# A change to a kernel

A Trainium2 kernel in raw Bass. Each change is traced through the code before it is run; then its result is given, and at the end why.

## The inputs

From the reference program:

~~~python
D_MODEL = 1024
BATCH = 1
SEQ = 1024
DEPTH = 1
DEC_BATCH = 8
DEC_SEQ = 4
PAST_LEN = 1024
PAGE_SIZE = 128
MIX_WIDTH = D_MODEL
ATTN_WIDTH = MIX_WIDTH // 2
CONV_WIDTH = MIX_WIDTH - ATTN_WIDTH
N_HEADS = 4
N_SUB = 2 * N_HEADS
HEAD_DIM = ATTN_WIDTH // N_SUB
CONV_K = 3
ROPE_THETA = 10000.0
Q_BLOCK = 128
PROJ_COLS = 3 * ATTN_WIDTH + 3 * CONV_WIDTH
N_GROUPS = 4
EXP_PER_GROUP = 8
N_EXPERTS = N_GROUPS * EXP_PER_GROUP
TOP_K_EXP = 2
D_EXPERT = D_MODEL // 4
NORM_EPS = 1e-6
SUBLN_EPS = 1e-5
kernel_name = 'hymba_diffattn_shortconv_hmoe_adaln_step'
~~~

The reference program's inputs, by name, type and shape:

~~~text
x_prompt: float32 [1, 1024, 1024]
x_sample: float32 [8, 4, 1024]
cache_k: float32 [1, 80, 128, 8, 64]
cache_v: float32 [1, 80, 128, 4, 128]
state_conv: float32 [1, 8, 2, 512]
page_table: int32 [8, 8]
c_prompt: float32 [1, 1024]
c_sample: float32 [8, 1024]
w_ada: float32 [1, 1024, 6144]
b_ada: float32 [1, 6144]
ln_mix: float32 [1, 1024]
w_in: float32 [1, 1024, 3072]
lam_q1: float32 [1, 64]
lam_k1: float32 [1, 64]
lam_q2: float32 [1, 64]
lam_k2: float32 [1, 64]
subln_g: float32 [1, 128]
w_conv: float32 [1, 3, 512]
w_out: float32 [1, 1024, 1024]
ln_ffn: float32 [1, 1024]
w_router_grp: float32 [1, 1024, 4]
b_router_grp: float32 [1, 4]
w_router_exp: float32 [1, 1024, 32]
b_router_exp: float32 [1, 32]
w_gate: float32 [1, 32, 1024, 256]
w_up: float32 [1, 32, 1024, 256]
w_down: float32 [1, 32, 256, 1024]
ln_final: float32 [1024]
~~~

## The kernel

This version passes the check below. Parts that the changes do not touch are left out, as marked.

~~~python
from contextlib import ExitStack
import concourse.bass as bass
import numpy as np
from concourse import mybir
F32 = mybir.dt.float32
F32R = mybir.dt.float32r
I32 = mybir.dt.int32
ALU = mybir.AluOpType
ACT = mybir.ActivationFunctionType
AX_X = mybir.AxisListType.X
P = 128
D = 1024
DC = D // P
SEQ = 1024
NSEQ, LNEW = 8, 4
NSAMP = NSEQ * LNEW
NT = SEQ // P + 1
# ... lines 18 to 22 left out
NE = NG * EPG
# ... lines 24 to 26 left out
MAXS = (2 * TOK // HT + NE + 1) // 2
TCOLS = MAXS + 2
# ... lines 29 to 84 left out
def build(nc, consts, x_prompt, x_sample, cache_k, cache_v, state_conv, page_table, c_prompt, c_sample,
# ... lines 86 to 107 left out
    with ExitStack() as ctx:
        K = 1024
        def at(name, off_bytes, shape, dt=F32):
            return nc.alloc_sbuf_tensor_at(name, shape, dt, offset=BASE + off_bytes)
        BASE = -(-nc.sbuf_base // 64) * 64
        psum = ctx.enter_context(nc.psum_tensor("psum", [P, 8, 512], F32))
        def sem(name):
            return ctx.enter_context(nc.semaphore(name))
        O_AB, O_X, O_W, O_H, O_VKQ, O_MA = 8 * K, 24 * K, 60 * K, 108 * K, 141 * K, 189 * K
# ... lines 117 to 120 left out
        def C(name, rows=P):
            a, b = _C[name]
            return cst[0:rows, a:b]
        ident = C("ident")
        rope = C("rope").rearrange("p (t c) -> p t c", t=NT)
        shift_p = at("shift_p", O_AB, [P, D]); scale_p = at("scale_p", O_AB + 4 * K, [P, D])
        shift_s = at("shift_s", O_AB + 8 * K, [P, D]); scale_s = at("scale_s", O_AB + 12 * K, [P, D])
        WADA = (O_MA, O_MA + 8 * K, O_H + 9 * K, O_H + 17 * K, O_H + 25 * K, O_VKQ + 34 * K)
# ... lines 129 to 132 left out
        cond = at("cond", O_H, [NSEQ + 1, D]); cth = at("cth", O_H + 4 * K, [NSEQ + 1, D])
        condT = at("condT", O_H + 8 * K, [P, DC, NSEQ + 1])
        mod = at("mod", O_VKQ, [NSEQ + 1, 6 * D])
        lnm = at("lnm", O_VKQ + 24 * K, [NSEQ + 1, D]); lnf = at("lnf", O_VKQ + 28 * K, [NSEQ + 1, D])
        lamv = at("lamv", O_VKQ + 32 * K, [P, 4, HD]); gsub = small[:, 96:224]
        wqkv = at("wqkv", O_W, [P, DC, 3 * AW])
        hT = at("hT", O_H, [P, DC, TOK])
        xin = [at(f"xin{i}", O_X + 4 * K * i, [P, D]) for i in range(3)]
        hrow = [at(f"hrow{i}", O_X + 12 * K + 4 * K * i, [P, D]) for i in range(2)]
        qrow = [at(f"qrow{i}", O_X + 20 * K + 2 * K * i, [P, AW]) for i in range(2)]
        krow = [at(f"krow{i}", O_X + 24 * K + 2 * K * i, [P, AW]) for i in range(2)]
        ropet = at("ropet", O_X + 28 * K, [P, AW]); junk = at("junk", O_X + 30 * K, [P, D])
        vs_row = at("vs_row", O_X + 34 * K, [P, AW])
        v_sb = at("v_sb", O_VKQ, [P, NT - 1, AW])
        kT = at("kT", O_VKQ + 16 * K, [P, HEADS, SEQ]); qT = at("qT", O_VKQ + 32 * K, [P, HEADS, SEQ])
        wcv = [at("wcv0", O_MA, [P, DC, 3, P]), at("wcv1", O_W + 12 * K, [P, DC, 3, P])]
        cg_sb = at("cg_sb", O_W + 24 * K, [P, TB]); bg_sb = at("bg_sb", O_W + 25 * K + 512, [P, TOK])
        mixC = at("mixC", O_W + 31 * K + 512, [P, 4, TOK])
# ... lines 151 to 155 left out
        pexp = at("pexp", O_H, [P, 2, SEQ])
        pexp2 = at("pexp2", O_H + 8 * K, [P, 2, SEQ])
        adiff = at("adiff", O_H + 16 * K, [P, SEQ])
        adT = at("adT", O_H + 20 * K, [P, SEQ // P, P])
# ... lines 160 to 162 left out
        mixA = at("mixA", O_MA, [P, 4, TOK])
        kseq = [at(f"kseq{i}", O_W + 8 * K * i, [P, 4, AW]) for i in range(3)]
        vseq = [at(f"vseq{i}", O_X + 16 * K * i, [P, PAGES, AW]) for i in range(2)]
        vnew = [at("vnew0", O_W + 28 * K + 512, [LNEW, AW]), at("vnew1", O_X + 32 * K, [LNEW, AW])]
        qbd = at("qbd", O_W + 24 * K, [P, NSEQ, 4, 32])
# ... lines 168 to 175 left out
        pt_sb = at("pt_sb", O_W + 28 * K, [1, NSEQ * PAGES], I32)
        wout = at("wout", O_VKQ, [P, DC, D])
        woutL = at("woutL", O_VKQ, [P, DC, D])
        woutH = [at("woutH0", O_VKQ + 36 * K, [P, 3, D]), at("woutH1", O_W + 8 * K, [P, DC - 3, D])]
        mixH = [at(f"mixH{i}", O_H + (20 + 4 * i) * K, [P, DC // 2, P]) for i in range(3)]
        mixL = [at(f"mixL{i}", o, [P, DC // 2, P]) for i, o in enumerate((O_H + 22 * K, O_H + 26 * K, O_W + 28 * K))]
        wrt = at("wrt", O_VKQ + 32 * K, [P, DC, NG + NE]); brt = at("brt", O_VKQ + 33 * K + 256, [P, NG + NE])
        logit = at("logit", O_VKQ + 33 * K + 512, [P, NT, NG + NE])
        gate_ap = at("gate_ap", O_W, [P, D]); gate_as = at("gate_as", O_W + 4 * K, [P, D])
        x1 = at("x1", O_X, [P, NT, D])
        h2row = [at(f"h2row{i}", O_H + 4 * K * i, [P, D]) for i in range(2)]
        h2T = [at(f"h2T{i}", O_H + 8 * K + 4 * K * i, [P, DC, P]) for i in range(2)]
        ojunk = at("ojunk", O_H + 16 * K, [P, D])
        otmp = at("otmp", O_H + 31 * K, [P, 512])
# ... lines 190 to 201 stand in the diff
        gidx = at("gidx", O_MA + 1024, [P, 1], I32)
        sidx = at("sidx", O_MA + 1088, [P, 1], I32)
        xg = at("xg", O_R + 21 * K, [P, D])
        xT = at("xT", O_R + 25 * K, [P, DC, P])
        th = at("th", O_R + 29 * K, [P, FE])
        gated = at("gated", O_R + 30 * K, [P, FE])
        hid = at("hid", O_R + 31 * K, [P, FE])
        hidT = at("hidT", O_R + 32 * K, [P, FC, P])
# ... lines 210 to 218 stand in the diff
        ratio = small[:, 30:31]
        r1s = [small[:, 32:36], small[:, 89:93]]
        hss, hrs, hsc = small[:, 36:40], small[:, 40:44], small[:, 44:48]
        lsum = small[:, 48:52]
        dmx, dl, dr = small[:, 52:57], small[:, 57:60], small[:, 60:64]
        sgn = small[:, 64:65]
        ss2, rs2 = small[:, 66:75], small[:, 75:84]
        R, off = {}, 0
        for name, n in (("ohs", NT * NE), ("oh1", NT * NE), ("oh2", NT * NE), ("el", NT * NE), ("ta", NT * NE), ("tb", NT * NE),
# ... lines 228 to 230 left out
                        ("lo", 2 * NT), ("hi", 2 * NT), ("pcol", 1)):
# ... lines 232 to 234 left out
        INC, MID = HCOLS, HCOLS + NE
        ones = at("ones", O_R + 15 * K, [P, P])
        slot_i = at("slot_i", O_R + 14 * K + 256, [P, 2 * NT], I32)
        slot_lo = at("slot_lo", O_R + 14 * K, [P, 2 * NT], I32)
        slot_hi = at("slot_hi", O_R + 14 * K + 128, [P, 2 * NT], I32)
        halves_i = at("halves_i", O_R + 14 * K + 384, [P, NE], I32)
        names = """const_in cond_in bias_in wada_in0 wada_in1 wada_in2 cond_th cond_act condT_ps condT_sb ada_ps ada_sb gain_done
        mod_out lam_in lam_exp lam_done wqkv_in x_in0 x_in1 x_in2 ssq_done rstd_done h_done hT_ps hT_sb qkv_ps
        q_done k_done v_done qT_ps kT_ps qT_sb kT_sb kv_out0 kv_out1 wcv_in0 wcv_in1 state_in state_ps state_sb_s
        cv_ps gates_sb cu_done conv_done nc_ps nc_sb nc_out ncT_done
        qz_done s_ps mask_done nmax_done exp_done adiff_done adT_ps adT_sb o_ps ssqh_done rstdh_done att_done attT_ps attT_sb
        dscore_ps page_in kseq_in0 kseq_in1 kseq_in2 vseq_in0 vseq_in1 kp_ps kp_sb0 kp_sb1 qbd_done ds_ps dnew_done dmax_done dexp_done pair_done
        da_ps da_sb do_ps osb_done pick_ps oT_sb ssqs_done rstds_done atts_done attsT_ps attsT_sb
        wout_in lead_done rest_done half_used rows_in mix_ps x1_done ssq2_done rstd2_done h2_done h2_out0 h2_out1 h2T_ps h2T_sb lg_ps lg_done
# ... lines 249 to 255 stand in the diff
        def rows(t):
            return P if t < NT - 1 else NSAMP
        def mixT(c, lo, n):
            return (mixA if c < 4 else mixC)[:, c % 4, lo:lo + n]
        MOD = {"shift_a": 0, "scale_a": 1, "gate_a": 2, "shift_f": 3, "scale_f": 4, "gate_f": 5}
        def load_mod(eng, name, dst_p, dst_s, s):
            a = MOD[name] * D
            eng.dma_start(dst_p[:, :], mod_dram[0, a:a + D].partition_broadcast(P)).then_inc(s, 16)
            for i in range(NSEQ):
                eng.dma_start(dst_s[LNEW * i:LNEW * i + LNEW, :],
                              mod_dram[1 + i, a:a + D].partition_broadcast(LNEW)).then_inc(s, 16)
        ROWSEMS = 16 * (1 + NSEQ)
        ADAB = 12
        def expert_steps(eng, step, mid):
            step(0, 0, 2)
            step(1, 1, 2)
            with eng.Fori(0, mid) as m:
                step(m + 2, 2, 2)
            step(mid + 2, 2, 1)
            step(mid + 3, 2, 0)
        def expert_of(eng, half):
            return eng.value_load(plan[0:1, bass.ds(half, 1)], min_val=0, max_val=NE - 1)
        def in_slots(eng, ea, eb, body):
            for hi in range(2):
                with eng.If((((ea >> 1) + (1 - hi)) & 1) > 0):
                    for lo in range(2):
                        with eng.If(((ea + (1 - lo)) & 1) > 0):
                            for far in range(2):
                                with eng.If(((eb - ea + (1 - far)) & 1) > 0):
                                    sa = 2 * hi + lo
# ... lines 286 to 292 left out
        W = S
        @block.sync
        def _(sp):
# ... lines 296 to 298 left out
            for b in range(ADAB):
# ... lines 300 to 303 left out
                if b == 9:
                    sp.wait_ge(W["mod_out"], 16)
                    load_mod(sp, "shift_a", shift_p, shift_s, S["rows_in"])
                    load_mod(sp, "scale_a", scale_p, scale_s, S["rows_in"])
# ... lines 308 to 318 left out
            for t in range(3, NT):
                sp.wait_ge(W["h_done"], t - 2)
                src = x_p[P * t:P * t + P, :] if t < NT - 1 else x_s
                sp.dma_start(xin[t % 3][0:rows(t), :], src).then_inc(S[f"x_in{t % 3}"], 16)
# ... lines 323 to 341 left out
            def load_keys(s):
                for g in range(2):
# ... lines 344 to 346 left out
                    for j in range(4):
                        page = page_of(sp, s, 4 * g + j)
                        sp.dma_start(kseq[n % 3][:, j, :], kc[bass.ds(page, 1)].rearrange("o p c -> p (o c)")).then_inc(S[f"kseq_in{n % 3}"], 16)
# ... lines 350 to 362 left out
            load_mod(sp, "gate_a", gate_ap, gate_as, S["rows_in"])
            sp.wait_ge(W["do_ps"], NSEQ)
            sp.wait_ge(W["pick_ps"], 1)
            load_mod(sp, "shift_f", shift_p, shift_s, S["rows_in"])
            load_mod(sp, "scale_f", scale_p, scale_s, S["rows_in"])
            for t in range(NT):
# ... lines 369 to 371 left out
                sp.dma_start(x1[0:rows(t), t, :], src).then_inc(S["rows_in"], 16)
# ... lines 373 to 384 left out
            load_mod(sp, "gate_f", gate_fp, gate_fs, S["rows_in"])
            sp.dma_start(lnfin[:, :], ln_final.partition_broadcast(P)).then_inc(S["rows_in"], 16)
# ... lines 387 to 393 left out
            mid = sp.value_load(plan[0:1, MID:MID + 1], min_val=NE // 2 - 4, max_val=MAXS - 4)
            for e in range(SLOTS, NE):
# ... lines 396 to 399 left out
                if e > SLOTS:
                    sp.wait_ge(W["y_ps"], steps_before)
                    load_down(e - 1)
                steps_before = steps
            sp.wait_ge(W["y_ps"], steps_before)
            load_down(NE - 1)
            sp.wait_ge(W["y_out"], 16 * mid + 64)
            sp.sem_inc(S["go_on"], 1)
            def load_pair(t):
# ... lines 409 to 420 stand in the diff
                sp.dma_start(dst, fin[t % 2][0:rows(t), :]).then_inc(S[f"fin_out{t % 2}"], 16)
            sp.wait_ge(W["fin_out0"], 16 * 5)
            sp.wait_ge(W["fin_out1"], 16 * 4)
            sp.wait_ge(W["kv_out0"], 32 * 5)
            sp.wait_ge(W["kv_out1"], 32 * 4)
            sp.wait_ge(W["nc_out"], 32)
        def bank(b, n=512, rows_=P):
            return psum[0:rows_, b, 0:n]
        @block.tensor
        def _(pe):
            mm, tr = nc.tensor.matmul, nc.tensor.transpose
            def three_passes(out, xH, xL, wH, wL, chunks, begin=True, end=True):
                parts = ((xH, wH), (xH, wL), (xL, wH))
                for c in range(chunks):
                    for k, (x, w) in enumerate(parts):
                        ins = mm(out, r32(x(c)), r32(w(c)), start=(begin and c == 0 and k == 0), stop=(end and c == chunks - 1 and k == 2))
# ... lines 437 to 454 left out
            def x_transposes(t):
# ... lines 456 to 458 left out
                n = rows(t)
# ... lines 460 to 462 left out
            def qk_transposes(t):
                n = rows(t)
# ... lines 465 to 473 left out
            for t in range(NT):
                n = rows(t)
# ... lines 476 to 478 left out
                for j, name in enumerate(("q", "k", "v")):
                    if t >= 1:
                        pe.wait_ge(W[f"{name}_done"], t)
                    for c in range(DC):
                        last = mm(psum[0:n, 2 + j, :], hT[:, c, P * t:P * t + n], wqkv[:, c, AW * j:AW * j + AW],
# ... lines 484 to 498 left out
            for i in range(4):
                pe.wait_ge(W[f"wcv_in{i % 2}"], 48 * (i // 2 + 1))
                for tb in range(3):
# ... lines 502 to 505 left out
                    for j in (1, 2, 0):
                        for c in range(DC):
                            last = mm(psum[:, 3 * (n % 2) + j, 0:TB], wcv[i % 2][:, c, j, :], hT[:, c, TB * tb:TB * tb + TB],
# ... lines 509 to 592 left out
            def sample_weights_T(s):
                pe.wait_ge(W["pair_done"], s + 1)
                pe.wait_ge(W["dnew_done"], min(s + 2, NSEQ))
                for p in range(PAGES + 1):
                    m = P if p < PAGES else LNEW
                    last = mm(psum[0:m, 7, 16 * p:16 * p + 16], pdec[s % 2][:, P * p:P * p + m], pairs[s % 2][:, :], start=True, stop=True)
                last.then_inc(S["da_ps"], 1)
            def sample_values(s):
# ... lines 601 to 604 left out
                for p in range(PAGES):
                    j = p % 4
                    mm(psum[32 * j:32 * j + 32, 6, :], aTs[s % 2][:, p, :], vseq[s % 2][:, p, :], start=(p < 4), stop=(p >= 4 and j > 0))
                mm(psum[0:32, 6, :], aTs[s % 2][0:LNEW, PAGES, :], vnew[s % 2][:, :], start=False, stop=True).then_inc(S["do_ps"], 1)
# ... lines 609 to 624 left out
            for s in range(NSEQ):
                for h in range(HEADS):
                    a = (NSEQ - 1 - s) * LNEW
                    last = mm(psum[32 * h:32 * h + 32, 5, 0:P], pick[:, h, a:a + NSAMP], osb[s][:, P * h:P * h + P],
                              start=(s == 0), stop=(s == NSEQ - 1))
            last.then_inc(S["pick_ps"], 1)
            def router(t):
                n = rows(t)
# ... lines 633 to 638 left out
            def logits_of(t):
                n = rows(t)
# ... lines 641 to 643 left out
                for c in range(DC):
                    last = mm(psum[0:n, 6, 0:NG + NE], h2T[t % 2][:, c, 0:n], wrt[:, c, :], start=(c == 0), stop=(c == DC - 1))
                last.then_inc(S["lg_ps"], 1)
            pe.wait_ge(W["wout_in"], 16 * 5)
            for t in range(NT):
                n = rows(t)
# ... lines 650 to 677 left out
            pe.wait_ge(W["attsT_sb"], 1)
            pe.wait_ge(W["x1_done"], 2 * NT)
            ohs = R["ohs"]
            mm(psum[:, 0, 0:NT * NE], C("upper"), ohs, start=True, stop=True)
            mm(psum[:, 1, 0:NT * NE], ones[:, :], ohs, start=True, stop=True).then_inc(S["cnt_ps"], 1)
            pe.wait_ge(W["tcols_done"], 1)
# ... lines 684 to 690 stand in the diff
            def gather_transposes():
                for c in range(DC):
                    last = tr(psum[:, c // 4, P * (c % 4):P * (c % 4) + P], xg[:, c:D:DC], ident)
                last.then_inc(S["xgT_ps"], 1)
            def down_products(j, again):
                ea, eb = expert_of(pe, 2 * j), expert_of(pe, 2 * j + 1)
                if again:
                    pe.wait_ge(W["y_done"], j)
                pe.wait_ge(W["hidT_sb"], j + 1)
                def products(sa, sb):
# ... lines 701 to 703 left out
                    for n in range(2):
                        a = slice(512 * n, 512 * n + 512)
                        for c in range(FC):
                            mm(psum[0:HT, 5 + n, :], hidT[:, c, 0:HT], wdn[sa][:, c, a], start=(c == 0), stop=(c == FC - 1))
                            last = mm(psum[HT:P, 5 + n, :], hidT[:, c, HT:P], wdn[sb][:, c, a], start=(c == 0), stop=(c == FC - 1))
                    last.then_inc(S["y_ps"], 1)
                in_slots(pe, ea, eb, products)
            def expert_products(j, before, left):
                ea, eb = expert_of(pe, 2 * j), expert_of(pe, 2 * j + 1)
                pe.wait_ge(W["xT_sb"], j + 1)
                def products(sa, sb):
# ... lines 715 to 717 left out
                    for c in range(DC):
                        for lo, s in ((0, sa), (HT, sb)):
                            last = mm(psum[lo:lo + HT, 2, :].rearrange("p (g n) -> p g n", g=2), xT[:, c, lo:lo + HT],
# ... lines 721 to 726 left out
                if before:
                    down_products(j - 1, before == 2)
# ... lines 729 to 734 left out
            expert_steps(pe, expert_products, mid)
            down_products(mid + 3, True)
# ... lines 737 to 741 left out
        def _(act):
            A = nc.scalar.activation
            steps = [0]
            def link(ins):
                steps[0] += 1
                ins.then_inc(S["act_step"], 1)
                act.wait_ge(S["act_step"], steps[0])
            act.wait_ge(W["cond_in"], 32)
            A(cth[:, :], cond[:, :], ACT.Tanh, scale=0.5).then_inc(S["cond_th"], 1)
            def squares(t):
                n = rows(t)
# ... lines 753 to 756 left out
            def copy_hT(t):
                n = rows(t)
                act.wait_ge(W["hT_ps"], t + 1)
                nc.scalar.copy(hT[:, :, P * t:P * t + n], psum[:, 0:2, :].rearrange("p b (c n) -> p (b c) n", c=4)[:, :, 0:n]).then_inc(S["hT_sb"], 1)
            act.wait_ge(W["condT_ps"], 1)
            for n in range(2 * ADAB):
# ... lines 763 to 769 left out
                nc.scalar.copy(r32(wadaH[n % 3][:, :, :]), wada[n % 6][:, :, :]).then_inc(S["lead_done"], 1)
# ... lines 771 to 776 left out
            for t in range(NT):
# ... lines 778 to 786 left out
                nc.scalar.copy(dst, psum[0:n, 4, :]).then_inc(S["v_done"], 1)
# ... lines 788 to 794 left out
            for i in range(4):
                for tb in range(3):
# ... lines 797 to 800 left out
                    nc.scalar.copy(cg_sb[:, :], psum[:, 3 * (n % 2) + 1, 0:TB]).then_inc(S["gates_sb"], 1)
                    if tb == 0 and i >= 1:
                        act.wait_ge(W["conv_done"], 2 * i)
                    nc.scalar.copy(bg_sb[:, TB * tb:TB * tb + TB], psum[:, 3 * (n % 2), 0:TB]).then_inc(S["gates_sb"], 1)
# ... lines 805 to 822 left out
            def copy_attT(i):
                act.wait_ge(W["attT_ps"], i + 1)
                nc.scalar.copy(mixA[:, :, P * i:P * i + P], psum[:, 6 + i % 2, :].rearrange("p (h n) -> p h n", h=HEADS)).then_inc(S["attT_sb"], 1)
# ... lines 826 to 828 left out
            for w in range(8 * HEADS):
# ... lines 830 to 833 left out
                nc.scalar.copy(adT[:, 0:i + 1, :], psum[:, 4:6, :].rearrange("p b (c n) -> p (b c) n", c=4)[:, 0:i + 1, :]).then_inc(S["adT_sb"], 1)
                if w + 1 < 8 * HEADS:
                    exps(w + 1, 1)
                if w == 2:
                    act.wait_ge(W["nc_ps"], 1)
                    nc.scalar.copy(nc_row[:, :], psum[0:18, 7, :]).then_inc(S["nc_sb"], 1)
# ... lines 840 to 845 left out
            for g in range(2 * NSEQ + 4):
                if g < 2 * NSEQ:
                    if g >= 2:
                        act.wait_ge(W["dscore_ps"], g - 1)
                    for p in (0, 2):
                        n = 4 * g + p
                        act.wait_ge(W["kp_ps"], n + 1)
                        nc.scalar.copy(kTh[g % 2][:, :, P * p:P * p + P], psum[:, 4, :].rearrange("p (c n) -> p c n", c=4)).then_inc(S["kp_sb0"], 1)
# ... lines 854 to 862 left out
                if g >= 5 and g % 2 == 1:
                    s = (g - 5) // 2
                    act.wait_ge(W["do_ps"], s + 1)
                    nc.scalar.copy(osb[s][:, :], psum[:, 6, :]).then_inc(S["osb_done"], 1)
                if g in (9, 11, 13):
                    act.wait_ge(W["wout_in"], 80)
                    c = (g - 9) // 2
                    nc.scalar.copy(r32(lead_of_wout(c)), wout[:, c, :]).then_inc(S["lead_done"], 1)
            for c in range(3, DC):
                nc.scalar.copy(r32(lead_of_wout(c)), wout[:, c, :]).then_inc(S["lead_done"], 1)
            def copy_h2T(t):
                n = rows(t)
# ... lines 875 to 877 left out
                nc.scalar.copy(h2T[t % 2][:, :, 0:n], psum[:, 4:6, :].rearrange("p b (c n) -> p (b c) n", c=4)[:, :, 0:n]).then_inc(S["h2T_sb"], 1)
            def lead_of_mix(m):
                t, half = divmod(m, 2)
                n = rows(t)
# ... lines 882 to 887 left out
                nc.scalar.copy(r32(mixH[m % 3][:, :, 0:n]), src).then_inc(S["lead_done"], 1)
# ... lines 889 to 891 left out
            for h in range(HEADS):
                nc.scalar.copy(orow[:, h, :], psum[32 * h:32 * h + 32, 5, 0:P]).then_inc(S["oT_sb"], 1)
# ... lines 894 to 898 left out
            for t in range(NT):
                n = rows(t)
                if t == 1:
                    act.wait_ge(W["attsT_ps"], 1)
                    nc.scalar.copy(mixA[:, :, SEQ:TOK], psum[:, 7, 0:HEADS * NSAMP].rearrange("p (h n) -> p h n", h=HEADS)).then_inc(S["attsT_sb"], 1)
# ... lines 904 to 912 left out
                A(ojunk[0:n, :], x1[0:n, t, :], ACT.Square, accum_out=ss2[0:n, t:t + 1]).then_inc(S["ssq2_done"], 1)
            copy_h2T(NT - 1)
            act.wait_ge(W["rexp_in"], 1)
            A(R["ge"], R["gs"], ACT.Exp).then_inc(S["rexp_done"], 1)
            act.wait_ge(W["rexp_in"], 2)
            A(R["ee"], R["dd"], ACT.Exp).then_inc(S["rexp_done"], 1)
            act.wait_ge(W["plan_done"], 1)
# ... lines 920 to 930 stand in the diff
                    act.wait_ge(W["hid_done"], j)
                A(th[:, :], psum[:, 2, 0:FE], ACT.Tanh, scale=0.5).then_inc(S["th_done"], 1)
# ... lines 933 to 956 stand in the diff
                A(fjunk[0:n, :], x1[0:n, t, :], ACT.Square, accum_out=ss2[0:n, t:t + 1]).then_inc(S["ssq3_done"], 1)
        @block.vector
        def _(dve):
            TT, TS, STT = nc.vector.tensor_tensor, nc.vector.tensor_scalar, nc.vector.scalar_tensor_tensor
            RED = nc.vector.tensor_reduce
            steps = [0]
            def link(ins):
                steps[0] += 1
                ins.then_inc(S["dve_step"], 1)
                dve.wait_ge(S["dve_step"], steps[0])
            dve.wait_ge(W["cond_th"], 1)
            STT(cond[:, :], cth[:, :], 1.0, cond[:, :], ALU.add, ALU.mult).then_inc(S["cond_act"], 1)
            dve.wait_ge(W["condT_ps"], 1)
            link(TS(condT[:, :, :], psum[:, 7, 0:DC * 9].rearrange("p (c s) -> p c s", c=DC), 0.5, None, ALU.mult))
            link(nc.vector.tensor_copy(r32(condTH[:, :, :]), condT[:, :, :]))
            TT(r32(condTL[:, :, :]), condT[:, :, :], condTH[:, :, :], ALU.subtract).then_inc(S["condT_sb"], 1)
# ... lines 973 to 975 left out
            RED(l4, lamv[:, 0:4:2, :], AX_X, ALU.add).then_inc(S["lam_done"], 1)
            dve.wait_ge(W["bias_in"], 48)
            def rest_of_ada(n):
                dve.wait_ge(W["lead_done"], n + 1)
                TT(r32(wadaL[n % 6][:, :, :]), wada[n % 6][:, :, :], wadaH[n % 3][:, :, :], ALU.subtract).then_inc(S["rest_done"], 1)
# ... lines 981 to 983 left out
            link(TT(neglam, small[:, 86:87], small[:, 85:86], ALU.subtract))
            link(TS(neglam, neglam, -LAM_INIT, None, ALU.add))
            link(TS(gsub, gsub, 1.0 - LAM_INIT, None, ALU.mult))
            dve.wait_ge(W["const_in"], 16)
            link(STT(sgn, C("sub1"), neglam, C("sub0"), ALU.mult, ALU.add))
            for b in range(ADAB):
# ... lines 990 to 994 left out
                TT(mod[:, a], psum[0:9, b % 2, :], mod[:, a], ALU.add).then_inc(S["ada_sb"], 1)
                for name, ln in (("scale_a", lnm), ("scale_f", lnf)):
                    if b == 2 * MOD[name] + 1:
                        dve.wait_ge(W["ada_sb"], b + 1)
                        a = slice(MOD[name] * D, MOD[name] * D + D)
                        STT(mod[:, a], mod[:, a], 1.0, ln[:, :], ALU.add, ALU.mult).then_inc(S["gain_done"], 1)
            def mod_row(t, which):
                return (which[0] if t < NT - 1 else which[1])[0:rows(t), :]
            def make_h(t):
                n = rows(t)
# ... lines 1005 to 1008 left out
                link(STT(h, xin[t % 3][0:n, :], rstd[0:n, t:t + 1], mod_row(t, (scale_p, scale_s)), ALU.mult, ALU.mult))
                TT(h, h, mod_row(t, (shift_p, shift_s)), ALU.add).then_inc(S["h_done"], 1)
            def rotate(t, name, b, row):
                n = rows(t)
# ... lines 1013 to 1024 left out
                TT(dst, dst, tmp, ALU.add).then_inc(S[f"{name}_done"], 1)
                dve.wait_ge(W[f"{name}_done"], t + 1)
            dve.wait_ge(W["rows_in"], 2 * ROWSEMS)
# ... lines 1028 to 1035 left out
            samples = cuT[:, :, 2 + SEQ:].rearrange("p c (s n) -> p c s n", s=NSEQ)
# ... lines 1037 to 1069 left out
            def maxima(w, u):
# ... lines 1071 to 1073 left out
                TT(diag, diag, C("mask"), ALU.add).then_inc(S["mask_done"], 1)
# ... lines 1075 to 1087 left out
            for w in range(8 * HEADS):
# ... lines 1089 to 1100 left out
                STT(adiff[:, 0:nk], p2[:, 1, 0:nk], ratio, p2[:, 0, 0:nk], ALU.mult, ALU.add).then_inc(S["adiff_done"], 1)
# ... lines 1102 to 1125 left out
            def sample_maxima(s):
                b = s % 2
                dve.wait_ge(W["ds_ps"], s + 1)
                TT(snew[b][:, :], psum[:, 7, 256:256 + LNEW], C("dmask"), ALU.add).then_inc(S["dnew_done"], 1)
# ... lines 1130 to 1133 left out
                TS(dmx[:, 3 + b:4 + b], dmx[:, 2:3], -1.0, None, ALU.mult).then_inc(S["dmax_done"], 1)
# ... lines 1135 to 1141 left out
            def sample_pairs(s):
# ... lines 1143 to 1146 left out
                TS(pairs[s % 2][:, :], C("pair"), dr[:, 1:2], None, ALU.mult).then_inc(S["pair_done"], 1)
# ... lines 1148 to 1159 left out
            for c in range(DC):
                dve.wait_ge(W["lead_done"], 2 * ADAB + c + 1)
                TT(r32(woutL[:, c, :]), wout[:, c, :], lead_of_wout(c), ALU.subtract).then_inc(S["rest_done"], 1)
            def rest_of_mix(m):
# ... lines 1164 to 1167 left out
                TT(r32(mixL[m % 3][:, :, 0:n]), src, mixH[m % 3][:, :, 0:n], ALU.subtract).then_inc(S["rest_done"], 1)
# ... lines 1169 to 1175 left out
            def make_h2(t):
# ... lines 1177 to 1183 left out
                TT(h, h, mod_row(t, (shift_p, shift_s)), ALU.add).then_inc(S["h2_done"], 1)
            def take_logits(t):
                n = rows(t)
                dve.wait_ge(W["lg_ps"], t + 1)
                TT(logit[0:n, t, :], psum[0:n, 6, 0:NG + NE], brt[0:n, :], ALU.add).then_inc(S["lg_done"], 1)
            dve.wait_ge(W["wout_in"], 80)
            link(nc.vector.memset(logit[:, NT - 1, :], 0.0))
            dve.wait_ge(W["rows_in"], 5 * ROWSEMS + 16 * NT)
            for t in range(NT):
# ... lines 1193 to 1198 left out
                for j in range(2):
# ... lines 1200 to 1203 left out
                    link(TT(otmp[0:n, :], psum[0:n, 2 * (t % 2) + j, :], mod_row(t, (gate_ap, gate_as))[:, a], ALU.mult))
                    TT(x1[0:n, t, a], x1[0:n, t, a], otmp[0:n, :], ALU.add).then_inc(S["x1_done"], 1)
# ... lines 1206 to 1217 left out
            iota4, iota32 = C("iota")[:, 0:NG], C("iota")[:, 0:NE]
            def first_max(eq, oh, scores_, top, k, iota, mn):
                link(RED(top, scores_, AX_X, ALU.max))
                link(TT(eq, scores_, bc(top, [P, NT, k], (2,)), ALU.is_equal))
                link(STT(eq, eq, -64.0, bc(iota, [P, NT, k], (1,)), ALU.mult, ALU.add))
                link(RED(mn, eq, AX_X, ALU.min))
                link(TT(oh, eq, bc(mn, [P, NT, k], (2,)), ALU.is_equal))
            first_max(r3("eq4", NG), r3("ohg", NG), LG, R["gm"], NG, iota4, R["mn"])
            TT(r3("gs", NG), LG, bc(R["gm"], [P, NT, NG], (2,)), ALU.subtract).then_inc(S["rexp_in"], 1)
            link(TS(R["pen"], R["ohg"], -NEG, NEG, ALU.mult, ALU.add))
            el4 = R["el"].rearrange("p (t g e) -> p t g e", g=NG, e=EPG)
            link(TT(el4, LE.rearrange("p t (g e) -> p t g e", g=NG), bc(r3("pen", NG), [P, NT, NG, EPG], (3,)), ALU.add))
            first_max(r3("ta", NE), r3("oh1", NE), r3("el", NE), R["m1"], NE, iota32, R["mn"])
            link(STT(r3("el", NE), r3("oh1", NE), 2 * NEG, r3("el", NE), ALU.mult, ALU.add))
            first_max(r3("ta", NE), r3("oh2", NE), r3("el", NE), R["m2"], NE, iota32, R["mn"])
            TT(R["dd"], R["m2"], R["m1"], ALU.subtract).then_inc(S["rexp_in"], 1)
            for k, by_turn in (("oh1", "el"), ("oh2", "tb")):
                link(TT(R[by_turn].rearrange("p (t e g) -> p t e g", e=EPG, g=NG),
                        R[k].rearrange("p (t g e) -> p t e g", e=EPG, g=NG),
                        bc(C("valid"), [P, NT, EPG, NG], (2, 3)), ALU.mult))
            TT(R["ohs"], R["el"], R["tb"], ALU.add).then_inc(S["oh_done"], 1)
            dve.wait_ge(W["rexp_done"], 1)
            link(RED(R["gsum"], r3("ge", NG), AX_X, ALU.add))
            link(nc.vector.reciprocal(R["gp"], R["gsum"]))
            dve.wait_ge(W["rexp_done"], 2)
            link(TS(R["ws"], R["ee"], 1.0, None, ALU.add))
            link(nc.vector.reciprocal(R["ws"], R["ws"]))
            link(TT(cw[:, 0, :], R["ws"], R["gp"], ALU.mult))
            link(TT(cw[:, 1, :], cw[:, 0, :], R["ee"], ALU.mult))
# ... lines 1247 to 1249 left out
            for t in range(1, NT):
                link(TT(base[:, t, :], tot[:, t - 1, :], base[:, t - 1, :], ALU.add))
            link(TT(R["cnt"], tot[:, NT - 1, :], base[:, NT - 1, :], ALU.add))
            link(TS(R["cnt"], R["cnt"], float(HT - 1), None, ALU.add))
            link(nc.vector.tensor_copy(halves_i[:, :], R["cnt"]))
            link(TS(halves_i[:, :], halves_i[:, :], 6, None, ALU.logical_shift_right))
            link(nc.vector.tensor_copy(R["nt"], halves_i[:, :]))
            link(TS(R["nt"], R["nt"], 1.0, None, ALU.max))
            cur, nxt = "inca", "incb"
            link(nc.vector.tensor_copy(R[cur], R["nt"]))
            for d in (1, 2, 4, 8, 16):
                nc.vector.tensor_copy(R[nxt][:, 0:d], R[cur][:, 0:d])
                link(TT(R[nxt][:, d:], R[cur][:, d:], R[cur][:, 0:NE - d], ALU.add))
                cur, nxt = nxt, cur
            inc = R[cur]
            link(TT(R["first"], inc, R["nt"], ALU.subtract))
            link(TT(R["ta"][:, 0:NE], inc, C("tilecol").to_broadcast([P, NE]), ALU.is_le))
            pcol = R["pcol"]
            link(RED(pcol, R["ta"][:, 0:NE], AX_X, ALU.add))
            TS(pcol, pcol, float(NE - 1), None, ALU.min).then_inc(S["tcols_done"], 1)
            link(TS(R["mn"][0:1, 0:1], inc[0:1, NE - 1:NE], -7.0, None, ALU.add))
            link(nc.vector.tensor_copy(plan[0:1, MID + 1:MID + 2], R["mn"][0:1, 0:1]))
            link(TS(plan[0:1, MID:MID + 1], plan[0:1, MID + 1:MID + 2], 1, None, ALU.logical_shift_right))
# ... lines 1273 to 1275 left out
            link(TT(base, psum[:, 0, 0:NT * NE].rearrange("p (t e) -> p t e", e=NE), base, ALU.add))
            link(STT(base, bc(R["first"], [P, NT, NE], (1,)), float(HT), base, ALU.mult, ALU.add))
            slot = R["slot"].rearrange("p (t k) -> p t k", k=2)
            for k, name in enumerate(("el", "tb")):
                link(TT(r3("ta", NE), r3(name, NE), base, ALU.mult))
                link(RED(slot[:, :, k], r3("ta", NE), AX_X, ALU.add))
            link(nc.vector.tensor_copy(slot_i[:, :], R["slot"]))
            flat_i = slot_i[:, :]
            link(TS(slot_lo[:, :], flat_i, P - 1, None, ALU.bitwise_and))
            link(TS(slot_hi[:, :], flat_i, 7, None, ALU.logical_shift_right))
            link(nc.vector.tensor_copy(R["lo"], slot_lo[:, :]))
            link(nc.vector.tensor_copy(R["hi"], slot_hi[:, :]))
            for n in range(2 * NT):
# ... lines 1289 to 1295 stand in the diff
            link(TS(vmap[:, 1, :], psum[:, 2, 0:TCOLS], TOK + 0.5, float(-TOK), ALU.is_gt, ALU.mult))
            link(STT(vmap[:, 0, :], psum[:, 2, 0:TCOLS], -1.0, vmap[:, 0, :], ALU.add, ALU.add))
# ... lines 1298 to 1323 stand in the diff
            finish(NT - 1)
        @block.gpsimd
        def _(pool):
            steps = [0]
            def link(ins):
                steps[0] += 1
                ins.then_inc(S["pool_step"], 1)
                pool.wait_ge(S["pool_step"], steps[0])
            def inverse_root(dst, src, width, eps, done):
                link(nc.gpsimd.tensor_scalar(src, src, 1.0 / width, eps, ALU.mult, ALU.add))
                n, m = src.shape
                nc.gpsimd.tensor_tensor(dst, src, C("half", n).to_broadcast([n, m]), ALU.pow).then_inc(done, 1)
# ... lines 1336 to 1339 left out
            store_mod(0, 2 * D, 4, 1)
            def root(t):
                n = rows(t)
                pool.wait_ge(W["ssq_done"], t + 1)
                inverse_root(rstd[0:n, t:t + 1], ssq[0:n, t:t + 1], D, NORM_EPS, S["rstd_done"])
            for t in range(3):
                root(t)
            store_mod(2 * D, 6 * D, 12, 2)
            for t in range(NT):
                n = rows(t)
# ... lines 1350 to 1370 left out
            def load_values(s):
                if s >= 2:
                    pool.wait_ge(W["do_ps"], s - 1)
                for p in range(PAGES):
                    page = page_of(pool, s, p)
                    pool.dma_start(vseq[s % 2][:, p, :], vc[bass.ds(page, 1)].rearrange("o p c -> p (o c)")).then_inc(S[f"vseq_in{s % 2}"], 16)
# ... lines 1377 to 1394 left out
            for t in range(NT):
                n = rows(t)
                pool.wait_ge(W["ssq2_done"], t + 1)
                inverse_root(rs2[0:n, t:t + 1], ss2[0:n, t:t + 1], D, NORM_EPS, S["rstd2_done"])
# ... lines 1399 to 1405 left out
            mid = pool.value_load(plan[0:1, MID:MID + 1], min_val=NE // 2 - 4, max_val=MAXS - 4)
            def gather_rows(j):
                nc.gpsimd.tensor_copy(gidx[:, :], xrow[:, bass.ds(j, 1)]).then_inc(S["gidx_done"], 1)
# ... lines 1409 to 1412 left out
            def scatter_rows(j):
                pool.wait_ge(W["y_done"], j + 1)
                pool.sem_inc(S["go_on"], 1)
                nc.gpsimd.tensor_copy(sidx[:, :], yidx[:, bass.ds(j, 1)]).then_inc(S["sidx_done"], 1)
                pool.wait_ge(W["sidx_done"], j + 1)
                pool.sem_inc(S["go_on"], 1)
                nc.gpsimd.indirect_dma_start(y_dram, bass.IndirectOffsetOnAxis(ap=sidx[:, 0:1], axis=0), yrow[:, :], None,
                                             bounds_check=2 * TOK - 1, oob_is_err=False).then_inc(S["y_out"], 16)
# ... lines 1421 to 1433 left out
            for t in range(NT):
                n = rows(t)
                pool.wait_ge(W["ssq3_done"], t + 1)
# ... lines 1437 to 1460 left out
~~~

## The check

Each version is built for the chip and then run in the instruction-level simulator with its race detector on. The run must end, and the outputs must be finite and agree with the reference within bounds. A version can fail by a data race, a semaphore race, a deadlock, NaN or inf, wrong values, a read of memory that it has not written, or a refusal by the build. The simulator fills memory that was never written with NaN and refuses most reads of bytes that still belong to an earlier tile.

## Change 1, to the kernel above

~~~diff
--- before.py
+++ after.py
@@ -190,12 +190,15 @@
         O_R = O_VKQ + 15 * K
         rt = at("rt", O_R, [P, 3300])
         lsel = [at(f"lsel{i}", O_MA + 4 * K + 512 * i, [P, P]) for i in range(4)]
-        hsel = [at(f"hsel{i}", O_MA + 6 * K + 256 * i, [P, TCOLS]) for i in range(4)]
+        hsel = [at(f"hsel{i}", O_MA + 6 * K + 512 * i, [P, 2, TCOLS]) for i in range(4)]
         xrow = at("xrow", O_MA, [P, TCOLS], I32)
         yidx = at("yidx", O_MA + 256, [P, TCOLS], I32)
         plan = at("plan", O_MA + 10 * K, [1, HCOLS + NE + 2], I32)
         cw = at("cw", O_MA + 768, [P, 2, NT])
         vmap = at("vmap", O_MA + 8 * K, [P, 3, TCOLS])
+        wmap = at("wmap", O_MA + 11 * K, [P, 2, TCOLS])
+        wab = at("wab", O_MA + 1152, [P, 2])
+        gmul = at("gmul", O_R + 33 * K, [P, D])
         WSLOT = (O_W, O_W + 24 * K, O_W + 72 * K, O_W + 48 * K)
         wgu = [at(f"wgu{i}", o, [P, 2, DC, FE]) for i, o in enumerate(WSLOT)]
         wdn = [at(f"wdn{i}", o + 16 * K, [P, FC, D]) for i, o in enumerate(WSLOT)]
@@ -210,9 +213,10 @@
         yrow = at("yrow", O_MA + 12 * K, [P, D])
         gate_fp = at("gate_fp", O_AB, [P, D]); gate_fs = at("gate_fs", O_AB + 4 * K, [P, D])
         lnfin = at("lnfin", O_AB + 8 * K, [P, D])
-        yg = [[at(f"yg{i}_{k}", O_W + 8 * K * i + 4 * K * k, [P, D]) for k in range(2)] for i in range(3)]
-        fin = [at(f"fin{i}", O_W + 24 * K + 4 * K * i, [P, D]) for i in range(2)]
-        fjunk = at("fjunk", O_W + 32 * K, [P, D])
+        NYG = 6
+        yg = [[at(f"yg{i}_{k}", O_W + 8 * K * i + 4 * K * k, [P, D]) for k in range(2)] for i in range(NYG)]
+        fin = [at(f"fin{i}", O_W + 48 * K + 4 * K * i, [P, D]) for i in range(2)]
+        fjunk = at("fjunk", O_W + 56 * K, [P, D])
         ssq, rstd = small[:, 0:9], small[:, 9:18]
         neglam = small[:, 18:19]
         nm, ls, rl = small[:, 20:24], small[:, 24:28], small[:, 28:30]
@@ -249,7 +253,7 @@
         rexp_in rexp_done tcols_done plan_ps oh_done cnt_ps sel_done map_ps plan_done
         wgu_in0 wgu_in1 wgu_in2 wgu_in3 wdn_in0 wdn_in1 wdn_in2 wdn_in3 gidx_done sidx_done xg_in go_on
         xgT_ps xT_sb gu_ps th_done hid_done hidT_ps hidT_sb y_ps y_done y_out
-        yg_in0 yg_in1 yg_in2 comb_done scaled_done ssq3_done rstd3_done fin_done fin_out0 fin_out1
+        yg_in0 yg_in1 yg_in2 comb_done wab_done gmul_done yg_seen ssq3_done rstd3_done fin_done fin_out0 fin_out1
         dve_step act_step pool_step m_dve_step""".split()
         S = {n: sem(n) for n in names}
         block = ctx.enter_context(nc.Block())
@@ -409,12 +413,12 @@
                 n = rows(t)
                 for k in range(2):
                     a = TOK * k + P * t
-                    sp.dma_start(yg[t % 3][k][0:n, :], y_dram[a:a + n, :]).then_inc(S[f"yg_in{t % 3}"], 16)
+                    sp.dma_start(yg[t % NYG][k][0:n, :], y_dram[a:a + n, :]).then_inc(S[f"yg_in{t % 3}"], 16)
             for t in range(3):
                 load_pair(t)
             for t in range(NT):
                 if t + 3 < NT:
-                    sp.wait_ge(W["comb_done"], t + 1)
+                    sp.wait_ge(W["yg_seen"], t + 1)
                     load_pair(t + 3)
                 sp.wait_ge(W["fin_done"], t + 1)
                 dst = y_p[P * t:P * t + P, :] if t < NT - 1 else y_s
@@ -684,7 +688,7 @@
             tr(psum[0:1, 7, 0:P], R["pcol"], ident).then_inc(S["plan_ps"], 1)
             for n in range(2 * NT):
                 pe.wait_ge(W["sel_done"], n + 1)
-                last = mm(psum[:, 2, 0:TCOLS], lsel[n % 4][:, :], hsel[n % 4][:, :], start=(n == 0), stop=(n == 2 * NT - 1))
+                last = mm(psum[:, 2, 0:2 * TCOLS], lsel[n % 4][:, :], hsel[n % 4][:, :, :].rearrange("p k n -> p (k n)"), start=(n == 0), stop=(n == 2 * NT - 1))
                 last.then_inc(S["map_ps"], 1)
             pe.wait_ge(W["plan_done"], 1)
             mid = pe.value_load(plan[0:1, MID:MID + 1], min_val=NE // 2 - 4, max_val=MAXS - 4)
@@ -920,11 +924,6 @@
             mid = act.value_load(plan[0:1, MID:MID + 1], min_val=NE // 2 - 4, max_val=MAXS - 4)
             def copy_xT():
                 nc.scalar.copy(xT[:, :, :], psum[:, 0:2, :].rearrange("p b (c n) -> p (b c) n", c=4)).then_inc(S["xT_sb"], 1)
-            def copy_y(j, stored):
-                act.wait_ge(W["y_ps"], j + 1)
-                if stored:
-                    act.wait_ge(W["y_out"], 16 * j)
-                nc.scalar.copy(yrow[:, :], psum[:, 5:7, :].rearrange("p b n -> p (b n)")).then_inc(S["y_done"], 1)
             def expert_copies(j, before, left):
                 act.wait_ge(W["gu_ps"], j + 1)
                 if before:
@@ -933,24 +932,13 @@
                 if left:
                     act.wait_ge(W["xgT_ps"], j + 2)
                     copy_xT()
-                if before:
-                    copy_y(j - 1, before == 2)
                 act.wait_ge(W["hidT_ps"], j + 1)
                 nc.scalar.copy(hidT[:, :, :], psum[:, 4, 0:FE].rearrange("p (c n) -> p c n", c=FC)).then_inc(S["hidT_sb"], 1)
             act.wait_ge(W["xgT_ps"], 1)
             copy_xT()
             expert_steps(act, expert_copies, mid)
-            copy_y(mid + 3, True)
-            def scaled(t):
-                n = rows(t)
-                act.wait_ge(W[f"yg_in{t % 3}"], 32 * (t // 3 + 1))
-                y0 = yg[t % 3][0][0:n, :]
-                nc.scalar.mul(y0, y0, cw[0:n, 0, t:t + 1]).then_inc(S["scaled_done"], 1)
-            scaled(0)
             for t in range(NT):
                 n = rows(t)
-                if t + 1 < NT:
-                    scaled(t + 1)
                 act.wait_ge(W["comb_done"], t + 1)
                 if t >= 1:
                     act.wait_ge(W["ssq3_done"], t)
@@ -1289,7 +1277,9 @@
                 if n >= 4:
                     dve.wait_ge(W["map_ps"], n - 3)
                 TS(lsel[n % 4][:, :], C("iota"), R["lo"][:, n:n + 1], None, ALU.is_equal)
-                TS(hsel[n % 4][:, :], C("iota")[:, 0:TCOLS], R["hi"][:, n:n + 1], C("tokid")[:, n:n + 1],
+                TS(hsel[n % 4][:, 1, :], C("iota")[:, 0:TCOLS], R["hi"][:, n:n + 1], cw[:, n % 2, n // 2:n // 2 + 1],
+                   ALU.is_equal, ALU.mult)
+                TS(hsel[n % 4][:, 0, :], C("iota")[:, 0:TCOLS], R["hi"][:, n:n + 1], C("tokid")[:, n:n + 1],
                    ALU.is_equal, ALU.mult).then_inc(S["sel_done"], 1)
             dve.wait_ge(W["map_ps"], 2 * NT)
             link(TS(vmap[:, 0, :], psum[:, 2, 0:TCOLS], 0.0, float(NOROW), ALU.is_equal, ALU.mult))
@@ -1298,26 +1288,43 @@
             link(TT(vmap[:, 1, :], vmap[:, 1, :], vmap[:, 0, :], ALU.add))
             link(nc.vector.tensor_copy(xrow[:, :], vmap[:, 1, :]))
             nc.vector.tensor_copy(yidx[:, :], vmap[:, 0, :]).then_inc(S["plan_done"], 1)
+            link(TS(vmap[:, 2, :], vmap[:, 1, :], SEQ - 0.5, None, ALU.is_gt))
+            link(TT(wmap[:, 1, :], vmap[:, 2, :], psum[:, 2, TCOLS:2 * TCOLS], ALU.mult))
+            link(TT(wmap[:, 0, :], psum[:, 2, TCOLS:2 * TCOLS], wmap[:, 1, :], ALU.subtract))
+            dve.wait_ge(W["rows_in"], 6 * ROWSEMS + 16 * NT + 16)
             mid = dve.value_load(plan[0:1, MID:MID + 1], min_val=NE // 2 - 4, max_val=MAXS - 4)
             def expert_gates(j, before, left):
                 dve.wait_ge(W["th_done"], j + 1)
                 STT(gated[:, :], th[:, :], 1.0, psum[:, 2, 0:FE], ALU.add, ALU.mult).then_inc(S["m_dve_step"], 1)
                 dve.wait_ge(S["m_dve_step"], j + 1)
                 STT(hid[:, :], gated[:, :], 0.5, psum[:, 2, FE:2 * FE], ALU.mult, ALU.mult).then_inc(S["hid_done"], 1)
+                if before:
+                    weighted_rows(j - 1, before == 2)
+            def weighted_rows(j, stored):
+                nc.vector.tensor_copy(wab[:, :], wmap[:, :, bass.ds(j, 1)].rearrange("p k n -> p (k n)")).then_inc(S["wab_done"], 1)
+                dve.wait_ge(W["wab_done"], j + 1)
+                TS(gmul[:, :], gate_fp[:, :], wab[:, 0:1], wab[:, 1:2], ALU.mult, ALU.add).then_inc(S["gmul_done"], 1)
+                dve.wait_ge(W["gmul_done"], j + 1)
+                dve.wait_ge(W["y_ps"], j + 1)
+                if stored:
+                    dve.wait_ge(W["y_out"], 16 * j)
+                TT(yrow[:, :], psum[:, 5:7, :].rearrange("p b n -> p (b n)"), gmul[:, :], ALU.mult).then_inc(S["y_done"], 1)
             expert_steps(dve, expert_gates, mid)
+            weighted_rows(mid + 3, True)
             def finish(t):
                 n = rows(t)
                 dve.wait_ge(W["rstd3_done"], t + 1)
                 if t >= 2:
                     dve.wait_ge(W[f"fin_out{t % 2}"], 16 * (t // 2))
                 STT(fin[t % 2][0:n, :], x1[0:n, t, :], rs2[0:n, t:t + 1], lnfin[0:n, :], ALU.mult, ALU.mult).then_inc(S["fin_done"], 1)
-            dve.wait_ge(W["rows_in"], 6 * ROWSEMS + 16 * NT + 16)
             for t in range(NT):
                 n = rows(t)
-                dve.wait_ge(W["scaled_done"], t + 1)
-                y0, y1 = yg[t % 3][0][0:n, :], yg[t % 3][1][0:n, :]
-                link(STT(y0, y1, cw[0:n, 1, t:t + 1], y0, ALU.mult, ALU.add))
-                link(TT(y0, y0, mod_row(t, (gate_fp, gate_fs)), ALU.mult))
+                dve.wait_ge(W[f"yg_in{t % 3}"], 32 * (t // 3 + 1))
+                y0, y1 = yg[t % NYG][0][0:n, :], yg[t % NYG][1][0:n, :]
+                TT(y0, y0, y1, ALU.add).then_inc(S["yg_seen"], 1)
+                dve.wait_ge(W["yg_seen"], t + 1)
+                if t == NT - 1:
+                    link(TT(y0, y0, gate_fs[0:n, :], ALU.mult))
                 TT(x1[0:n, t, :], x1[0:n, t, :], y0, ALU.add).then_inc(S["comb_done"], 1)
                 if t >= 1:
                     finish(t - 1)
~~~

### Trace

1. Hunks in order.
   - Buffers: `hsel` becomes [P, 2, TCOLS] at a 512 B pitch. New are `wmap` (O_MA+11K), `wab` (O_MA+1152) and `gmul` (O_R+33K, [P, D]).
   - `yg` gets NYG = 6 pairs; `fin` moves to O_W+48K and `fjunk` to O_W+56K.
   - Semaphores: `scaled_done` leaves; `wab_done`, `gmul_done`, `yg_seen` enter.
   - sp: loads go to `yg[t % NYG]`, and the reload waits on `yg_seen`.
   - PE: the map matmul writes `psum[:, 2, 0:2 * TCOLS]`.
   - ACT: `copy_y` and `scaled` are removed.
   - DVE selection: a second `TS` writes weights into `hsel`.
   - DVE after `plan_done`: builds `wmap` from bank 2; waits for `rows_in` earlier; `weighted_rows` writes `wab`, `gmul`, `yrow`; the final combine is rewritten.

2. Sizes of `hsel`. With HT = 64 (the shift by 6 and the rounding by HT-1 match) and TOK = 1056, MAXS = (33 + 32 + 1)//2 = 33 and TCOLS = 35. One `hsel` is 2*35*4 = 280 B, under 512, and four end at O_MA+8K, where `vmap` starts. `vmap` takes 420 B. `wmap` takes 280 B from O_MA+11K and stops before `yrow` at O_MA+12K. `plan` at O_MA+10K holds HCOLS+34 words; HCOLS is left out, and 1 KiB allows HCOLS up to 222. The map output is 70 fp32 columns, within one bank.

3. Address of `gmul`. O_VKQ = 141K and `O_R = O_VKQ + 15 * K` = 156K, so O_R+33K = 189K. O_MA is also 189K. `gmul` is 1024 fp32 = 4 KiB per partition, so it covers O_MA to O_MA+4K. Inside are `xrow` (O_MA), `yidx` (O_MA+256), `cw` (O_MA+768), `gidx` (O_MA+1024), `sidx` (O_MA+1088) and `wab` (O_MA+1152). Does something make them dead by then? `cw` is: its last reads are the `hsel` writes. The others are live through the expert loop: Pool reads `xrow[:, bass.ds(j, 1)]` in `gather_rows`, writes `gidx`, reads `yidx[:, bass.ds(j, 1)]` and writes `sidx` in `scatter_rows`.

4. Values after the first `weighted_rows(0)`. `TS(gmul[:, :], gate_fp[:, :], ...)` replaces `xrow` and `yidx` by the bits of float products. `scatter_rows(0)` waits for `y_done` >= 1, which comes after that write, then copies `yidx[:, 0]`, now a float pattern read as int32. Such a number is far above 2*TOK-1 or negative for ordinary gates. With `bounds_check=2 * TOK - 1, oob_is_err=False` the rows are dropped, so y_dram would miss them. If nothing stops the run sooner, as a refusal of the read of `yidx` would, that is a value fault.

5. Is the overwrite ordered against Pool? DVE reaches `gmul` for row 0 in step 1, after `th_done` >= 2. That chain goes back through `gu_ps`, `xT_sb`, `xgT_ps` to the gather of row block 1. The placement of `gather_rows(2)` in Pool's steps is left out. If it precedes `scatter_rows(0)`, its read of `xrow` and write of `gidx` have no edge to the DVE write, since no DVE wait covers a third gather.

6. If it follows, take the scatter DMA instead. It is issued with `ap=sidx[:, 0:1]` and completes with `y_out`. In `weighted_rows(1, True)` the write of `gmul`, covering `sidx`, comes before `dve.wait_ge(W["y_out"], 16 * j)`. The DVE's waits before that write are `th_done` and `wab_done`, and neither carries the scatter's completion by a printed line. By the Trainium skill's DMA page, a DMA's data is only settled at its full completion count, so DVE may write the offsets while the DMA still uses them. The first placement leaves an unordered pair, and the second likely does too.

7. The `wmap` lines. `nc.vector.tensor_copy(yidx...).then_inc(S["plan_done"], 1)` now precedes
   `link(TT(wmap[:, 1, :], vmap[:, 2, :], psum[:, 2, TCOLS:2 * TCOLS], ALU.mult))` and the following `TT`, which also reads bank 2. PE waits for `plan_done` >= 1, then for gather and `xT_sb`, and `expert_products(0, ...)` writes `psum[lo:lo + HT, 2, :]`. Before the change every read of bank 2 in the plan came before the increment. Is there a later DVE-to-PE edge before step 0's matmul? `xgT_ps` comes from PE, `xT_sb` from ACT, and ACT too waits only for `plan_done` and `xgT_ps`. The gather goes through Pool, whose printed wait value here is not shown, but the only DVE increment announcing this phase is `plan_done`. The later DVE increments are `dve_step`, used by DVE's own `link`, and `hid_done`, which follows `th_done`. So PE's first write of bank 2 has nothing that orders it after DVE's two reads. The Trainium skill's PSUM page says two engines on one bank and quadrant must be kept apart by a semaphore; a 2 µs gather usually separates them in time, but that is no edge.

8. The `vmap[:, 1, :]` and `vmap[:, 2, :]` accesses stay on DVE with `link` between the instructions. `TS(... SEQ - 0.5, is_gt)` separates sample rows; `wmap[:, 1]` carries the weight for those and `wmap[:, 0]` for prompt rows. `gmul = gate_fp*w0 + w1` is the intended factor, and the last tile gets `gate_fs` in the combine. The arithmetic of this split closes.

9. `hsel` weights: n = 2t+k, `cw[:, n % 2, n // 2]` matches `cw[:, k, t]`, written through `link`. Both `TS` are on DVE and only the second increments `sel_done`; in-order DVE completion covers the first, as it already covers the preceding `lsel` write.

10. Does the new place of the y copy block? `weighted_rows(j-1)` waits for `y_ps` >= j after `hid_done` j+1. PE's `down_products(j-1)` needs `hidT_sb` >= j, from step j-1, and `y_done` >= j-1. No cycle shows. `yrow` is rewritten only after `y_out` >= 16*j. TT takes one PSUM input and one SBUF input, which is legal.

11. Combine: at t = 3, sp loads pair 6 into slot 0 after `yg_seen` >= 4. The x1 addition of t = 0 read slot 0 earlier and `finish(0)`, run at t = 1, waited through `rstd3_done`, which follows `comb_done`. So the slot is free. `yg_in0` reaches 64 only from a load issued after `yg_seen` >= 1, itself after the wait for 32. Six pairs end at O_W+48K, `fin` at +56K, `fjunk` at +60K, all inside the weight slots drained by `y_out`.

12. Weighing. Two faults are unordered accesses: bank 2 read by DVE after `plan_done` against PE's first gate product (step 7), and `gmul` on top of `xrow`, `yidx`, `gidx` and `sidx` (steps 3 to 6). The first comes earliest. The overlap would also spoil the scatter indices, but with the race detector on, a race is met before the comparison. Forecast: a data race.

Verdict before the run: it fails with a data race (chance of passing: 2 in 100).

### Result

The version failed with a data race.

~~~text
PsumBankConflict: PSUM bank conflict (core 0): PE WRITE(psum) and the earlier DVE READ(psum) both use PSUM bank 2, partitions 0-31, and nothing orders them: the earlier instruction is DVE instruction #851 and engine PE is only synchronized with DVE instructions through #848.
Prior Instruction I-10811 : DVE TensorTensor wait:S[dve_step]>=272 out=[dt.float32@wmap_184_set:[[70, 128], [1, 35]]] in=[dt.float32@psum_set+1059:[[4096, 128], [1, 35]], dt.float32@wmap_184_set+35:[[70, 128], [1, 35]]] op=AluOpType.subtract  update:S[dve_step]++1
Current Instruction I-5065 :  PE Matmult wait:S[wgu_in0]>=R[PE_tmp_5062] out=[dt.float32@psum_set+1024:[[4096, 64], [1, 512]]] in=[dt.float32@wgu0_187_set:[[4096, 128], [2048, 2], [1, 256]], dt.float32@xT_198_set:[[1024, 128], [1, 64]]] start_tensor_calc=True stop_tensor_calc=False tile_size=(128, 64) tile_position=(0, 0) 
~~~

## Trying a fix

Step 7 found this: DVE #851 is the subtract reading `psum_set+1059` for `wmap[:, 0, :]`, while PE knows DVE only through #848, the `yidx` copy carrying `plan_done`. The repair increments after both reads, and moves `gmul` off O_MA, the overlap of steps 3 to 6.

~~~diff
--- before.py
+++ after.py
@@ -199,5 +199,5 @@
         wmap = at("wmap", O_MA + 11 * K, [P, 2, TCOLS])
         wab = at("wab", O_MA + 1152, [P, 2])
-        gmul = at("gmul", O_R + 33 * K, [P, D])
+        gmul = at("gmul", O_AB + 12 * K, [P, D])
         WSLOT = (O_W, O_W + 24 * K, O_W + 72 * K, O_W + 48 * K)
         wgu = [at(f"wgu{i}", o, [P, 2, DC, FE]) for i, o in enumerate(WSLOT)]
@@ -1288,8 +1288,8 @@
             link(TT(vmap[:, 1, :], vmap[:, 1, :], vmap[:, 0, :], ALU.add))
             link(nc.vector.tensor_copy(xrow[:, :], vmap[:, 1, :]))
-            nc.vector.tensor_copy(yidx[:, :], vmap[:, 0, :]).then_inc(S["plan_done"], 1)
             link(TS(vmap[:, 2, :], vmap[:, 1, :], SEQ - 0.5, None, ALU.is_gt))
             link(TT(wmap[:, 1, :], vmap[:, 2, :], psum[:, 2, TCOLS:2 * TCOLS], ALU.mult))
             link(TT(wmap[:, 0, :], psum[:, 2, TCOLS:2 * TCOLS], wmap[:, 1, :], ALU.subtract))
+            nc.vector.tensor_copy(yidx[:, :], vmap[:, 0, :]).then_inc(S["plan_done"], 1)
             dve.wait_ge(W["rows_in"], 6 * ROWSEMS + 16 * NT + 16)
             mid = dve.value_load(plan[0:1, MID:MID + 1], min_val=NE // 2 - 4, max_val=MAXS - 4)
~~~

The `plan_done` increment on the `yidx` copy now follows both bank 2 reads, and PE reaches the first gate product only behind the first gather, which Pool issues after `plan_done` >= 2; no count changes. `gmul` takes O_AB+12K to O_AB+16K, past `lnfin` and before `x1`; `scale_s`, which held those bytes, was last read by DVE in `make_h2`. The index tables survive. The remaining risk is a wait in a left-out line of the expert loop that relied on the removed ACT copy. A pass is likely. Chance of passing: 85 in 100.

The patched version passed the check.

The run confirms both edits together, though not on a chip; neither was run alone, so the need to move `gmul` rests on the addresses. This is a cure: the reads now precede the `plan_done` increment on the `yidx` copy. It gives up overlap of three DVE operations with the waiting engines' start. A separate DVE increment, awaited by PE before its first gate product, would also serve. That `make_h2` last reads `scale_s` rests on left-out lines.

## Why change 1 failed

The deciding rule is the message's, and the Trainium skill's PSUM page agrees: two engines on one bank and quadrant need a semaphore between them. Before the change, DVE's plan reads of the bank all preceded the `plan_done` increment on the `yidx` copy, so that one increment protected them. On a chip an overlap would raise `PSUM_COLLISION` and spoil data. The gather's latency probably separates the pair in time, but guarantees nothing (not run).

The trace in hindsight. Step 7 decided it and named the pair, the bank and the missing edge.

Step 4 is false for a slot that holds no token in "far above 2*TOK-1 or negative": both of its weights are 0, so `gmul` is 0 there, and the index read from it is 0, which is in bounds. That row would go to row 0 of `y_dram` and not be dropped; the value fault stands.

Step 6 is false in "The DVE's waits before that write are `th_done` and `wab_done`": `m_dve_step` is also waited there, though it orders only DVE with itself, and so are `gmul_done` and `y_ps` in the preceding `weighted_rows(0)`. Step 10 is false in "only after `y_out` >= 16*j": for its `weighted_rows(j-1)` the wait is 16*(j-1). Step 7's list of the later DVE increments is incomplete: it leaves out `m_dve_step`, `wab_done`, `gmul_done`, `y_done`, `yg_seen`, `comb_done` and `fin_done`. Each first comes after the first `th_done` wait, so its conclusion stands.

Steps 5 and 6 rested on the left-out Pool schedule, so their race with Pool stays unproved. The overlap in steps 3 and 4 is plain arithmetic, 156K + 33K = 189K, and the patched version lacks it. The failing run settles step 7 only; the overlap's effect was not run by itself.

To carry over. When reads of a PSUM bank are added after the increment that releases it, follow every wait of the bank's next writer back to the reading engine and confirm that one covers the last read. For a new buffer placed by offset, reduce both base names to one number before calling it free.
